# A change to a kernel

A Trainium2 kernel in raw Bass. Each change is traced through the code before it is run; then its result is given, and at the end why.

## The inputs

From the reference program:

~~~python
D_MODEL = 2048
BATCH = 1
SEQ = 256
DEPTH = 1
HEAD_DIM = 64
MIX_WIDTH = D_MODEL
A_WIDTH = MIX_WIDTH // 2
B_WIDTH = MIX_WIDTH - A_WIDTH
A_HEADS = A_WIDTH // HEAD_DIM
B_Q_HEADS = B_WIDTH // HEAD_DIM
B_KV_HEADS = max(1, B_Q_HEADS // 8)
B_GROUP = B_Q_HEADS // B_KV_HEADS
KV_B_WIDTH = B_KV_HEADS * HEAD_DIM
QKV_WIDTH = 3 * A_WIDTH + B_WIDTH + 2 * KV_B_WIDTH
DILATED_PATTERNS = ((128, 1), (512, 4), (2048, 16))
SWA_WINDOW = 128
BLOCK = 128
D_FF = ((8 * D_MODEL // 3 + 255) // 256) * 256
PLE_DIM = 256
ALIBI_MAX_BIAS = 8.0
EPS = 1e-6
kernel_name = 'hybrid_dilated_swa_macaron_layer'
_drawn_inputs = setup_inputs
def setup_inputs(seed: int = 0) -> dict:
    key = jax.random.key(seed)
    keys = jax.random.split(key, 32)
    ctr = [0]
    def nk():
        ctr[0] += 1
        return keys[ctr[0] - 1]
    def w(shape, fan_in):
        return jax.random.normal(nk(), (DEPTH,) + shape, jnp.float32) * (fan_in ** -0.5)
    def gain(n):
        return 1.0 + 0.05 * jax.random.normal(nk(), (DEPTH, n), jnp.float32)
    def small(shape, scale):
        return scale * jax.random.normal(nk(), (DEPTH,) + shape, jnp.float32)
    return {
        'x': jax.random.normal(nk(), (BATCH, SEQ, D_MODEL), jnp.float32),
        'p': jax.random.normal(nk(), (DEPTH, BATCH, SEQ, PLE_DIM), jnp.float32),
        'g_ffn1_pre': gain(D_MODEL),
        'w_ffn1_gate': w((D_MODEL, D_FF), D_MODEL),
        'w_ffn1_up': w((D_MODEL, D_FF), D_MODEL),
        'w_ffn1_down': w((D_FF, D_MODEL), D_FF),
        'g_ffn1_post': gain(D_MODEL),
        'g_mix_pre': gain(D_MODEL),
        'w_qkv': w((D_MODEL, QKV_WIDTH), D_MODEL),
        'b_qkv': small((QKV_WIDTH,), 0.02),
        'attn_sinks': small((B_KV_HEADS, B_GROUP), 1.0),
        'g_out_a': gain(A_WIDTH),
        'g_out_b': gain(B_WIDTH),
        'w_o': w((MIX_WIDTH, D_MODEL), MIX_WIDTH),
        'b_o': small((D_MODEL,), 0.02),
        'g_mix_post': gain(D_MODEL),
        'g_ffn2_pre': gain(D_MODEL),
        'w_ffn2_gate': w((D_MODEL, D_FF), D_MODEL),
        'w_ffn2_up': w((D_MODEL, D_FF), D_MODEL),
        'w_ffn2_down': w((D_FF, D_MODEL), D_FF),
        'g_ffn2_post': gain(D_MODEL),
        'g_ple_pre': gain(D_MODEL),
        'w_ple_gate': w((D_MODEL, D_MODEL), D_MODEL),
        'w_ple_proj': w((PLE_DIM, D_MODEL), PLE_DIM),
        'g_ple_post': gain(D_MODEL),
    }
def setup_inputs(seed=0):
    import zlib
    import numpy as np
    out = dict(_drawn_inputs(seed))
    spreads = {}
    factors = {'g_out_b': 2.67,
     'b_o': 4.583,
     'g_ffn2_pre': 2.939,
     'g_ffn2_post': 4.181,
     'g_ple_pre': 17.917,
     'g_out_a': 3.781,
     'g_ple_post': 3.139}
    for name, (base, spread) in spreads.items():
        noise = np.random.default_rng([zlib.crc32(name.encode()), seed]).standard_normal(out[name].shape)
        drawn = base * np.exp(spread * noise) if base else spread * noise
        out[name] = jnp.asarray(drawn.astype(out[name].dtype))
    for name, factor in factors.items():
        out[name] = (out[name] * factor).astype(out[name].dtype)
    return out
~~~

## The kernel

This version passes the check below. Parts that the changes do not touch are left out, as marked.

~~~python
from contextlib import ExitStack
import concourse.bass as bass
from concourse import mybir
F32 = mybir.dt.float32
F32R = mybir.dt.float32r
BF16 = mybir.dt.bfloat16
I32 = mybir.dt.int32
ALU = mybir.AluOpType
ACT = mybir.ActivationFunctionType
AX = mybir.AxisListType
P = 128
NB = 512
RING = 4
CPS = 2
EPS = 1e-6
HD = 64
# ... lines 17 to 19 left out
def layer_program(nc, x, p, g_ffn1_pre, w_ffn1_gate, w_ffn1_up, w_ffn1_down, g_ffn1_post,
# ... lines 21 to 23 left out
    _, S, D = x.shape
    F = w_ffn1_gate.shape[2]
    QKV = w_qkv.shape[2]
    PLE = p.shape[3]
    AW = g_out_a.shape[1]
    AH = AW // HD
    BH = attn_sinks.shape[1] * attn_sinks.shape[2]
    KVH = attn_sinks.shape[1]
    H = AH + BH
    T = S // P
    KC = D // P
    FC = F // P
    NBD = D // NB
    FB = F // NB
    CB = NB // P
    KS, FS = KC // CPS, FC // CPS
    QB, TAIL = QKV // NB, QKV % NB
# ... lines 41 to 43 left out
    head_slope = slope[1::2] + slope[0::2]
    S_FFN1 = 0
    S_DOWN1 = S_FFN1 + 2 * KS * FB
    S_QKV = S_DOWN1 + NBD * FS
    S_WO = S_QKV + (QB + 1) * KS
# ... lines 49 to 53 left out
    QH = 3 * AW
    KB = QH + BH * HD
    VB = KB + KVH * HD
    ZK, ZQ, ZKB = AW, 2 * AW, 2 * AW + BH * HD
    ZW = ZKB + KVH * HD
    QKV_BLOCKS = [(QH, NB), (KB, TAIL), (QH + NB, NB)] + [(part * AW + half * NB, NB)
                                                          for half in range(AW // NB) for part in range(3)]
    assert len(QKV_BLOCKS) == QB + 1 and sum(w for _, w in QKV_BLOCKS) == QKV
    B_QKV = 2 * FB + NBD
    B_WO = B_QKV + QB + 1
# ... lines 64 to 66 left out
    BPB = CB // CPS
    XU = KC // CPS
    U_X1 = 0
    U_H1 = U_X1 + XU
    U_MIX = U_H1 + BPB * FB
    U_O = U_MIX + XU
    U_X2 = U_O + XU
    U_H2 = U_X2 + XU
    U_P = U_H2 + BPB * FB
# ... lines 76 to 97 stand in the diff
        return w[0].rearrange("(c p) n -> p c n", p=P)
    with ExitStack() as ctx:
# ... lines 100 to 107 left out
        def sem(name):
            return ctx.enter_context(nc.semaphore(name))
# ... lines 110 to 112 left out
        x_high = sb("x_high", [P, KC, S], F32R)
        x_rest = sb("x_rest", [P, KC, S], F32R)
        resid = sb("resid", [P, T, D])
        branch = sb("branch", [P, T, D])
# ... lines 117 to 120 left out
        NG = 5
        G_FFN1, G_MIX, G_O, G_FFN2, G_PLE = (KC * k for k in range(NG))
        gain_in = branch[0:(NG - 1) * KC, 0, T * NB:T * NB + P]
        gain_T = sb("gain_T", [P, NG * KC])
# ... lines 125 to 128 left out
        rstd = sb("rstd", [P, NJOB, T])
# ... lines 130 to 139 left out
        bias_row = sb("bias_row", [P, QKV])
# ... lines 141 to 150 left out
        count_T = sb("count_T", [P, 3 * P])
        score = sb("score", [P, 2, 3 * P])
        prob = sb("prob", [P, 2, 3 * P])
        PTR = 4
        prob_T = sb("prob_T", [P, PTR, 3 * P])
# ... lines 156 to 173 left out
        bank = [ctx.enter_context(nc.psum_tensor(f"bank{i}", [P, NB], F32)) for i in range(8)]
        acc = [bank[0:2], bank[2:4]]
        turn = bank[4:8]
        w_landed = [sem(f"w_landed{k}") for k in range(RING)]
        w_high_done, w_rest_done, w_used = sem("w_high_done"), sem("w_rest_done"), sem("w_used")
        x_landed = [sem(f"x_landed{k}") for k in range(XU)]
# ... lines 180 to 186 stand in the diff
        gain_turned, gain_T_ready = sem("gain_turned"), sem("gain_T_ready")
        resid_ready = sem("resid_ready")
        turned = sem("turned")
        turn_high = sem("turn_high")
# ... lines 191 to 197 stand in the diff
        scored, scores_read, peak_found = sem("scored"), sem("scores_read"), sem("peak_found")
        peak_ready, prob_ready, prob_turned = sem("peak_ready"), sem("prob_ready"), sem("prob_turned")
        prob_T_a, prob_T_b = sem("prob_T_a"), sem("prob_T_b")
        weighed, o_ready = sem("weighed"), sem("o_ready")
        emb_ready, sig_ready, gated_ready = sem("emb_ready"), sem("sig_ready"), sem("gated_ready")
        def wait_prob_T(eng, h):
            if h < BH:
# ... lines 205 to 215 stand in the diff
            return 5 if pr < (PAIRS_B + PAIRS) // 2 else 8
        def blocks_for_values(h):
            if h < BH:
# ... lines 219 to 222 left out
        def _(sp):
            def load(n, k, src):
                if not (isinstance(n, int) and n < RING):
                    sp.wait_ge(w_rest_done, n - (RING - 1))
                sp.dma_start(raw[:, k, :, 0:src.shape[2]], src).then_inc(w_landed[k], 16)
# ... lines 228 to 253 left out
            for i, (col, width) in enumerate(QKV_BLOCKS):
                if i == 0:
                    load_block(S_QKV, w_qkv, RING, col)
# ... lines 257 to 271 stand in the diff
            sp.dma_start(p_sb[:], p[0, 0].rearrange("(t p) e -> p t e", p=P)).then_inc(p_landed, 16)
            for nb in range(NBD):
                load(S_PROJ + nb, nb, rows(w_ple_proj)[:, :, nb * NB:(nb + 1) * NB])
# ... lines 275 to 284 left out
        def _(pool):
# ... lines 286 to 316 left out
        def _(pe):
            def use_slot(n, k, high, rest, chunk, pair, first, last, width=NB):
                pe.wait_ge(w_rest_done, n + 1)
                for c in range(CPS):
                    for t in range(T):
                        o = pair[t][:, 0:width]
                        xh = high[:, chunk + c, t * P:(t + 1) * P]
                        xr = rest[:, chunk + c, t * P:(t + 1) * P]
                        nc.tensor.matmul(o, xh, w_high[:, k, c, 0:width], start=first and c == 0, stop=False)
                        nc.tensor.matmul(o, xh, w_rest[:, k, c, 0:width], start=False, stop=False)
                        ins = nc.tensor.matmul(o, xr, w_high[:, k, c, 0:width], start=False,
                                               stop=last and c == CPS - 1)
                ins.then_inc(w_used, 1)
            def turn_chunks(src, b):
                for c in range(CPS):
                    for t in range(T):
                        ins = nc.tensor.transpose(b[:, (c * T + t) * P:(c * T + t + 1) * P], src(t, c), ident[:])
                ins.then_inc(turned, 1)
            def turn_unit(src, u0, k, unit, sem_, need):
                pe.wait_ge(sem_, need)
                free = u0 + max(0, k - len(turn) + 1)
# ... lines 338 to 354 stand in the diff
                at = c * P if c < AW // P else ZQ + c * P - AW
                return z[:, t, at:at + P]
# ... lines 357 to 366 left out
            def turn_gains():
# ... lines 368 to 370 left out
                nc.tensor.transpose(turn[3][:, 0:n], gain_in, ident[0:n, 0:n]).then_inc(gain_turned, 1)
            def ffn(n0, b0, u_x, u_h, f):
                even, odd = acc[b0 % 2], acc[(b0 + 1) % 2]
                def turn_hidden(i):
                    pe.wait_ge(hidden_ready, f * FB + i)
                    pe.wait_ge(turn_rest, u_h - BPB + BPB * i)
# ... lines 377 to 385 stand in the diff
                x_block(n0 + KS, b0 + 1)
                if not f:
# ... lines 388 to 421 left out
            def turn_pair(pr):
                pe.wait_ge(z_ready, blocks_for_pair(pr))
# ... lines 424 to 429 stand in the diff
                if pr >= PAIRS_B:
                    for t in range(T):
                        ins = nc.tensor.transpose(pair_bank[:, S + t * P:S + (t + 1) * P],
                                                  z[:, t, ZK + at:ZK + at + P], ident[:])
                ins.then_inc(pair_turned, 1)
            def turn_count():
                pe.wait_ge(count_ready, 1)
                pe.wait_ge(pair_T_ready, 7)
                for c in range(3):
                    ins = nc.tensor.transpose(pair_bank[:, c * P:(c + 1) * P], count[:, c * P:(c + 1) * P], ident[:])
# ... lines 440 to 449 stand in the diff
                if g < BH:
# ... lines 451 to 468 stand in the diff
                wait_prob_T(pe, h)
                pe.wait_ge(z_ready, blocks_for_values(h))
                pe.wait_ge(ones_ready, 1)
                if h % 2 == 0 and h:
                    pe.wait_ge(o_ready, h // 2)
# ... lines 474 to 477 left out
                nc.tensor.matmul(o[1], w[:, P:2 * P], vals[:, 1, v, :], start=False, stop=True)
                nc.tensor.matmul(o[0], w[:, 2 * P:3 * P], vals[:, 0, v, :], start=True, stop=True
# ... lines 480 to 527 stand in the diff
                turn_unit(resid_chunk, U_PLE, k, k, resid_ready, R_PLE + k + 1)
            pe.wait_ge(p_landed, 16)
            pe.wait_ge(turn_rest, U_P)
            turn_chunks(lambda t, c: p_sb[:, t, c * P:(c + 1) * P], turn[len(turn) - 1])
            pe.wait_ge(turn_rest, U_PLE)
# ... lines 533 to 549 left out
        def _(act):
            def high(n, k):
                if isinstance(n, int) and n >= S_END:
                    return
                act.wait_ge(w_landed[k], 4 * n - 4 * k + 16)
                if not (isinstance(n, int) and n < RING):
                    act.wait_ge(w_used, n - (RING - 1))
                width = slot_width(n)
                nc.scalar.copy(w_high[:, k, :, 0:width], raw[:, k, :, 0:width]).then_inc(w_high_done, 1)
            def ahead(n, s0, count_, k0=0):
                for s in range(s0, s0 + count_):
                    high(n + s + RING, (k0 + s) % RING)
            def square(q, src, job, t, b):
                if not (isinstance(q, int) and q < 2):
                    act.wait_ge(squared, q - 1)
                nc.scalar.activation(junk[:, t % 2, :], src, ACT.Square, accum_out=stat[:, job, t, b]
                                     ).then_inc(squared, 1)
            def col(b):
# ... lines 568 to 579 stand in the diff
                    square(Q[job] + T * nb + t, resid[:, t, blk(nb)], job, t, col(nb))
# ... lines 581 to 587 stand in the diff
                        square_resid(job, k // BPB)
            def ffn(n0, b0, u_h, job):
                def silu(i):
                    act.wait_ge(w_used, n0 + KS + 2 * KS * i)
                    for t in range(T):
                        ins = nc.scalar.activation(silu_g[:, t, :], acc[b0 % 2][t][:], ACT.Silu,
                                                   scale=rstd[:, job, t:t + 1])
# ... lines 595 to 612 left out
            def down(n0, b0, job):
                for nb in range(NBD):
                    n = n0 + FS * nb
                    ahead(n, 0, FS - 1, FS * nb)
                    act.wait_ge(w_used, n + FS)
# ... lines 618 to 620 left out
            act.dma_start(gain1_in[:], g_ffn1_pre[0].rearrange("(c p) -> c p", p=P)).then_inc(gain1_landed, 16)
            act.wait_ge(ident_ready, 1)
# ... lines 623 to 629 stand in the diff
            for n, g in enumerate((g_mix_pre, None, g_ffn2_pre, g_ple_pre)):
                for src, at in [(g_out_a, 0), (g_out_b, AW // P)] if g is None else [(g, 0)]:
                    v = src[0].rearrange("(c p) -> c p", p=P)
                    act.dma_start(gain_in[n * KC + at:n * KC + at + v.shape[0], :], v).then_inc(gains_landed, 16)
# ... lines 634 to 638 left out
            def pair_out(pr):
                act.wait_ge(pair_turned, pr + 2)
                if pr >= 2:
                    act.wait_ge(scored, 2 * pr - 2)
                n = 1 if pr < PAIRS_B else 2
                nc.scalar.copy(qk_T[:, pr % 2, 0:n, :], pair_bank[:, 0:n * S].rearrange("p (n s) -> p n s", n=n)
                               ).then_inc(pair_T_ready, 1)
            def exps(g):
                act.wait_ge(peak_ready, g + 1)
                if g >= 2:
                    act.wait_ge(prob_turned, g - 1)
                nc.scalar.activation(prob[:, g % 2, 0:S], score[:, g % 2, 0:S], ACT.Exp,
                                     bias=neg_peak[:, g % 2, 1:2], scale=HD ** -0.5)
                if g < BH:
                    nc.scalar.activation(sink_e[:, g, :], neg_peak[:, g % 2, :], ACT.Exp, bias=sinks[:, g:g + 1])
                nc.scalar.activation(prob[:, g % 2, S:S + P], score[:, g % 2, S:S + P], ACT.Exp,
                                     bias=neg_peak[:, g % 2, 0:1], scale=HD ** -0.5).then_inc(prob_ready, 1)
            def prob_T_out(h):
# ... lines 657 to 707 stand in the diff
            act.wait_ge(turned, U_P + 1)
            nc.scalar.copy(p_high[:].rearrange("p c s -> p (c s)"), turn[len(turn) - 1][:]).then_inc(turn_high, 1)
            act.dma_start(ple_row[:], g_ple_post[:, :].to_broadcast([P, D])).then_inc(ple_row_landed, 16)
            for nb in range(NBD):
                act.wait_ge(w_used, S_PROJ + nb + 1)
                for t in range(T):
                    ins = nc.scalar.copy(emb[:, t, blk(nb)], acc[(B_PROJ + nb) % 2][t][:])
# ... lines 715 to 723 stand in the diff
                square_resid(J_PLE, nb)
            for nb in range(NBD):
                n = S_GATE + KS * nb
                ahead(n, 0 if nb else KS - RING, KS - 1 if nb else RING - 1)
                act.wait_ge(rstd_ready, J_PLE + 1)
                act.wait_ge(w_used, n + KS)
                if nb:
                    act.wait_ge(gated_ready, T * nb)
                for t in range(T):
                    ins = nc.scalar.activation(sig[:, t, :], acc[(B_GATE + nb) % 2][t][:], ACT.Sigmoid,
                                               scale=rstd[:, J_PLE, t:t + 1])
# ... lines 735 to 740 left out
        def _(dve):
# ... lines 742 to 746 left out
            def rest(n, k):
                if isinstance(n, int) and n >= S_END:
                    return
                dve.wait_ge(w_high_done, n + 1)
                width = slot_width(n)
                nc.vector.tensor_tensor(w_rest[:, k, :, 0:width], raw[:, k, :, 0:width],
                                        w_high[:, k, :, 0:width].bitcast(F32), ALU.subtract).then_inc(w_rest_done, 1)
            def ahead(n, s0, count_, k0=0):
                for s in range(s0, s0 + count_):
                    rest(n + s + RING, (k0 + s) % RING)
            def blk(b):
                return slice(b * NB, (b + 1) * NB)
            def reduce(job):
# ... lines 760 to 772 stand in the diff
                def update(k):
                    at = slice(k * UW, (k + 1) * UW)
# ... lines 775 to 778 left out
                    ins.then_inc(resid_ready, 1)
                return update
            def boundary(u0, gain, n0, update):
                dve.wait_ge(gain_T_ready, 2)
                update(0)
# ... lines 784 to 790 stand in the diff
                def gate_up(i):
                    dve.wait_ge(w_used, n0 + 2 * KS + 2 * KS * i)
# ... lines 793 to 819 left out
            def down(n0, b0, job, f):
                for nb in range(NBD):
# ... lines 822 to 830 left out
                    ins.then_inc(branch_ready, 1)
                    ahead(n, FS - 1, 1, FS * nb)
                dve.wait_ge(branch_ready, CREDIT + (2 * f + 1) * NBD)
                dve.wait_ge(rstd_ready, job + 1)
            nc.vector.memset(spare[:, 0:1], 0.0).then_inc(branch_ready, CREDIT)
            dve.wait_ge(gain_turned, 1)
# ... lines 837 to 843 stand in the diff
            down(S_DOWN1, 2 * FB, J_POST1, 0)
            boundary(U_MIX, G_MIX, S_QKV, add_branch(J_POST1))
            reduce(J_MIX)
            def project_out(i):
                col, width = QKV_BLOCKS[i]
                dve.wait_ge(w_used, S_QKV + KS * (i + 1))
# ... lines 850 to 892 left out
            def soften(g):
                dve.wait_ge(scored, g + 1)
# ... lines 895 to 901 stand in the diff
                nc.vector.reduce_max(peak[:, g % 2, 0:1], score[:, g % 2, S:S + P], axis=AX.X
                                     ).then_inc(peak_found, 1)
# ... lines 904 to 907 left out
                else:
                    ins = nc.vector.tensor_scalar(neg_peak[:, g % 2, :], peak[:, g % 2, :], -HD ** -0.5, None, ALU.mult)
                ins.then_inc(peak_ready, 1)
# ... lines 911 to 917 stand in the diff
                o = o_bank[:, 0:2 * T * VW].rearrange("p (n c) -> p n c", c=VW)
                if q < PAIRS_B:
# ... lines 920 to 922 left out
                    at = ZQ + q * P
                else:
                    step(nc.vector.reciprocal(denom[:], o[:, :, HD]))
                    at = (q - PAIRS_B) * P
                o4 = o_bank[:, 0:2 * T * VW].rearrange("p (h t c) -> p h t c", h=2, t=T)
                nc.vector.tensor_tensor(
# ... lines 929 to 953 stand in the diff
                    table_near()
                if L == L_HEAD + 5:
# ... lines 956 to 961 left out
                    table_a()
                if L == L_COUNT:
# ... lines 964 to 1022 stand in the diff
            reduce(J_IN2)
            ffn(S_FFN2, B_FFN2, U_H2, J_IN2, 1)
# ... lines 1025 to 1028 left out
            nc.vector.tensor_tensor(p_rest[:].rearrange("p c s -> p (c s)"), turn[len(turn) - 1][:],
                                    p_high[:].rearrange("p c s -> p (c s)").bitcast(F32), ALU.subtract
                                    ).then_inc(turn_rest, 1)
            for k in range(XU):
                if k + 1 < XU:
# ... lines 1034 to 1040 stand in the diff
            dve.wait_ge(ple_row_landed, 16)
            for nb in range(NBD):
                n = S_GATE + KS * nb
# ... lines 1044 to 1076 left out
~~~

## The check

Each version is built for the chip and then run in the instruction-level simulator with its race detector on. The run must end, and the outputs must be finite and agree with the reference within bounds. A version can fail by a data race, a semaphore race, a deadlock, NaN or inf, wrong values, a read of memory that it has not written, or a refusal by the build. The simulator fills memory that was never written with NaN and refuses most reads of bytes that still belong to an earlier tile.

## Change 1, to the kernel above

~~~diff
--- before.py
+++ after.py
@@ -76,22 +76,32 @@
     U_PLE = U_P + 1
     UW = NB // BPB
     O_UNITS = list(range(XU // 2, XU)) + list(range(XU // 2))
-    X_UNITS = list(range(XU))
     J_IN1, J_POST1, J_MIX, J_OB, J_OA, J_POSTM, J_IN2, J_POST2, J_PLE, J_POSTP = range(10)
     NJOB = 10
     OBLK = AW // NB
     squares = [T * (OBLK if j in (J_OA, J_OB) else NBD) for j in range(NJOB)]
     Q = [sum(squares[:j]) for j in range(NJOB + 1)]
-    R_MIX, R_O, R_X2, R_PLE, R_OUT = (XU * k for k in range(5))
+    R_MIX, R_X2, R_PLE, R_OUT = (XU * k for k in range(4))
     CREDIT = 2
+    HU = XU // 2
+    HALVES = [(0, 0), (1, 0), (0, 1), (1, 1)] + [(nb, half) for nb in range(2, NBD) for half in range(2)]
+    WO_SLOTS = ([(hb, k) for hb in (0, 1) for k in range(HU)] + [(hb, k) for hb in (2, 3) for k in range(HU, XU - 1)]
+                + [(hb, XU - 1) for hb in (2, 3)]
+                + [(hb, HU * HALVES[hb][1] + k) for hb in range(4, 2 * NBD) for k in range(HU)])
+    assert len(WO_SLOTS) == NBD * KS
+    HALF_FIRST = [[hb for hb, _ in WO_SLOTS].index(hb) for hb in range(2 * NBD)]
+    HALF_LAST = [max(j for j, slot in enumerate(WO_SLOTS) if slot[0] == hb) for hb in range(2 * NBD)]
     PAIRS_B, PAIRS = BH // 2, H // 2
     NSLOT = (QB + 1) * KS
+    L_END = NSLOT + NBD * KS
     L_KEYS = 2 * KS
     L_HEAD = L_KEYS + 2
     L_COUNT = L_KEYS + 4 * 5 + 3
-    G_TAIL = (NSLOT - L_HEAD) // 2
     G_VALS = BH + AH // 2
-    assert L_HEAD + 2 * (G_TAIL - 1) + 1 == NSLOT - 1 and G_TAIL - G_VALS < 4
+    WEIGH_AT = [L_HEAD + 2 * h + 2 for h in range(G_VALS)] + [NSLOT + d for d in (0, 1, 3, 3, 5, 6, 8, 10)]
+    PAIR_O_AT = [L_HEAD + 4 * q + 5 for q in range(G_VALS // 2)] + [NSLOT + d for d in (2, 4, 7, 11)]
+    O_TURN_AT = [NSLOT - KS + 1 + k for k in range(HU)] + [NSLOT + d for d in (3, 4, 7, 12)]
+    assert len(WEIGH_AT) == H and len(PAIR_O_AT) == PAIRS and len(O_TURN_AT) == XU
     def slot_width(n):
         return TAIL if isinstance(n, int) and S_QKV + KS <= n < S_QKV + 2 * KS else NB
     def rows(w):
@@ -180,7 +190,8 @@
         gain1_landed, gains_landed = sem("gain1_landed"), sem("gains_landed")
         sinks_landed, p_landed = sem("sinks_landed"), sem("p_landed")
         row_landed = [sem("row_landed0"), sem("row_landed1")]
-        bias_landed, mix_rows_landed = sem("bias_landed"), sem("mix_rows_landed")
+        bias_landed = sem("bias_landed")
+        bias_o_landed, gain_mix_landed = sem("bias_o_landed"), sem("gain_mix_landed")
         ple_row_landed, out_landed = sem("ple_row_landed"), sem("out_landed")
         pool_step, dve_step = sem("pool_step"), sem("dve_step")
         ident_ready, dist_ready = sem("ident_ready"), sem("dist_ready")
@@ -191,7 +202,7 @@
         turn_rest = sem("turn_rest")
         silu_ready, hidden_ready = sem("silu_ready"), sem("hidden_ready")
         squared, summed, rstd_ready = sem("squared"), sem("summed"), sem("rstd_ready")
-        biased, branch_ready = sem("biased"), sem("branch_ready")
+        half_out, branch_ready = sem("half_out"), sem("branch_ready")
         z_ready, ones_ready, swap_ready = sem("z_ready"), sem("ones_ready"), sem("swap_ready")
         count_ready, count_turned, count_T_ready = sem("count_ready"), sem("count_turned"), sem("count_T_ready")
         pair_turned, pair_T_ready = sem("pair_turned"), sem("pair_T_ready")
@@ -205,11 +216,9 @@
                 eng.wait_ge(prob_T_b, h + 1)
             else:
                 eng.wait_ge(prob_T_a, h - BH + 1)
-        pair_bank, o_bank = bank[6], bank[7]
-        def score_bank(g):
-            return bank[0] if g > G_TAIL and (g - G_TAIL) % 2 else bank[4]
-        def prob_bank(g):
-            return bank[1] if g > G_TAIL and (g - G_TAIL) % 2 else bank[5]
+        pair_bank, o_bank, score_bank, prob_bank = bank[6], bank[7], bank[4], bank[5]
+        def o_turn_bank(k):
+            return acc[B_WO % 2][k % 2] if k < HU else pair_bank
         def blocks_for_pair(pr):
             if pr < PAIRS_B:
                 return 2 if pr < PAIRS_B // 2 else 3
@@ -257,15 +266,9 @@
                     sp.wait_ge(w_used, S_QKV)
                     sp.dma_start(bias_row[:], b_qkv[:, :].to_broadcast([P, QKV])).then_inc(bias_landed, 16)
                 load_block(S_QKV + KS * i, w_qkv, KS, col, s0=0 if i else RING, width=width)
-            for nb in range(NBD):
-                for s in range(KS):
-                    if nb == 0 and s == RING:
-                        sp.wait_ge(z_ready, QB + 1)
-                        sp.dma_start(bias_row[:, 0:D], b_o[:, :].to_broadcast([P, D])).then_inc(mix_rows_landed, 16)
-                        sp.dma_start(bias_row[:, D:2 * D], g_mix_post[:, :].to_broadcast([P, D])
-                                     ).then_inc(mix_rows_landed, 16)
-                    c = CPS * O_UNITS[s]
-                    load(S_WO + KS * nb + s, s % RING, rows(w_o)[:, c:c + CPS, nb * NB:(nb + 1) * NB])
+            for j, (hb, k) in enumerate(WO_SLOTS):
+                nb, c = HALVES[hb][0], CPS * O_UNITS[k]
+                load(S_WO + j, j % RING, rows(w_o)[:, c:c + CPS, nb * NB:(nb + 1) * NB])
             ffn(S_FFN2, w_ffn2_gate, w_ffn2_up)
             down(S_DOWN2, w_ffn2_down, g_ffn2_post, 2 * NBD)
             sp.wait_ge(w_used, S_PROJ - FS + 1)
@@ -338,17 +341,17 @@
                 if free:
                     pe.wait_ge(turn_rest, free)
                 turn_chunks(lambda t, c: src(t, CPS * unit + c), turn[k % len(turn)])
-            def lead_block(n0, b, u0, turn_k, units=X_UNITS, turned_before=0, width=NB):
+            def lead_block(n0, b, u0, turn_k, turned_before=0):
                 for k in range(turned_before, 2):
                     turn_k(k)
                 for s in range(KS):
                     pe.wait_ge(turn_rest, u0 + s + 1)
-                    use_slot(n0 + s, s % RING, x_high, x_rest, CPS * units[s], acc[b % 2], s == 0, s == KS - 1, width)
+                    use_slot(n0 + s, s % RING, x_high, x_rest, CPS * s, acc[b % 2], s == 0, s == KS - 1)
                     if s + 2 < KS and s + 2 >= turned_before:
                         turn_k(s + 2)
-            def x_block(n0, b, units=X_UNITS, width=NB):
+            def x_block(n0, b):
                 for s in range(KS):
-                    use_slot(n0 + s, s % RING, x_high, x_rest, CPS * units[s], acc[b % 2], s == 0, s == KS - 1, width)
+                    use_slot(n0 + s, s % RING, x_high, x_rest, CPS * s, acc[b % 2], s == 0, s == KS - 1)
             def resid_chunk(t, c):
                 return resid[:, t, c * P:(c + 1) * P]
             def o_chunk(t, c):
@@ -377,9 +380,9 @@
                     for j in range(BPB):
                         turn_chunks(lambda t, c: hidden[:, t, (CPS * j + c) * P:(CPS * j + c + 1) * P], turn[j])
                 if f:
-                    pe.wait_ge(biased, T * (NBD - 1))
+                    pe.wait_ge(half_out, T * (2 * NBD - 1))
                     lead_block(n0, b0, u_x, lambda k: turn_unit(resid_chunk, u_x, k, k, resid_ready, R_X2 + k + 1))
-                    pe.wait_ge(biased, T * NBD)
+                    pe.wait_ge(half_out, T * 2 * NBD)
                 else:
                     lead_block(n0, b0, u_x, turn_x)
                     pe.wait_ge(gain_T_ready, 1)
@@ -424,6 +427,8 @@
                 pe.wait_ge(pair_T_ready, pr + 1)
                 if pr == 6:
                     pe.wait_ge(count_T_ready, 1)
+                if pr == PAIRS - 1:
+                    pe.wait_ge(turn_rest, U_O + HU + 2)
                 at = ZQ + pr * P if pr < PAIRS_B else (pr - PAIRS_B) * P
                 for t in range(T):
                     ins = nc.tensor.transpose(pair_bank[:, t * P:(t + 1) * P], z[:, t, at:at + P], ident[:])
@@ -440,10 +445,7 @@
                 ins.then_inc(count_turned, 1)
             def scores(g):
                 pe.wait_ge(pair_T_ready, g // 2 + 2)
-                if g > G_TAIL:
-                    pe.wait_ge(scores_read, g - 1)
-                    pe.wait_ge(z_ready, QB + 1)
-                elif g:
+                if g:
                     pe.wait_ge(scores_read, g)
                 lo = HD * (g % 2)
                 q = qk_T[lo:lo + HD, (g // 2) % 2, 0, :]
@@ -451,18 +453,15 @@
                     k = kb_T[lo:lo + HD, (g // (BH // KVH) + g) % 2, :]
                 else:
                     k = qk_T[lo:lo + HD, (g // 2) % 2, 1, :]
-                b = score_bank(g)
+                b = score_bank
                 nc.tensor.matmul(b[:, 0:S], q[:, P:S], k, start=True, stop=True)
                 nc.tensor.matmul(b[:, S:S + P], q[:, 0:P], k[:, 0:P], start=True, stop=True).then_inc(scored, 1)
             def turn_prob(h):
                 pe.wait_ge(prob_ready, h + 1)
-                if h > G_TAIL:
-                    if h > G_TAIL + 1:
-                        wait_prob_T(pe, h - 2)
-                elif h:
+                if h:
                     wait_prob_T(pe, h - 1)
                 for c in range(3):
-                    ins = nc.tensor.transpose(prob_bank(h)[:, c * P:(c + 1) * P],
+                    ins = nc.tensor.transpose(prob_bank[:, c * P:(c + 1) * P],
                                               prob[:, h % 2, c * P:(c + 1) * P], ident[:])
                 ins.then_inc(prob_turned, 1)
             def weigh(h):
@@ -480,48 +479,62 @@
                                  ).then_inc(weighed, 1)
             def turn_mix(k):
                 turn_unit(resid_chunk, U_MIX, k, k, resid_ready, R_MIX + k + 1)
+            def turn_o(k):
+                pe.wait_ge(o_ready, 2 * (k + 1))
+                if k < 2:
+                    pe.wait_ge(z_ready, QB)
+                elif k < HU:
+                    pe.wait_ge(turn_rest, U_O + k - 1)
+                elif k == HU:
+                    pe.wait_ge(pair_T_ready, PAIRS)
+                elif k == HU + 2:
+                    pe.wait_ge(pair_T_ready, PAIRS + 1)
+                else:
+                    pe.wait_ge(turn_rest, U_O + k)
+                turn_chunks(lambda t, c: o_chunk(t, CPS * O_UNITS[k] + c), o_turn_bank(k))
             turn_mix(0)
             turn_mix(1)
-            for L in range(NSLOT):
-                i, s = divmod(L, KS)
-                if i == 0:
-                    pe.wait_ge(turn_rest, U_MIX + s + 1)
-                if i >= 2 and s == 0:
-                    pe.wait_ge(z_ready, i - 1)
-                use_slot(S_QKV + L, s % RING, x_high, x_rest, CPS * s, acc[(B_QKV + i) % 2], s == 0, s == KS - 1,
-                         QKV_BLOCKS[i][1])
+            for L in range(L_END):
+                if L < NSLOT:
+                    i, s = divmod(L, KS)
+                    if i == 0:
+                        pe.wait_ge(turn_rest, U_MIX + s + 1)
+                    if i >= 2 and s == 0:
+                        pe.wait_ge(z_ready, i - 1)
+                    use_slot(S_QKV + L, s % RING, x_high, x_rest, CPS * s, acc[(B_QKV + i) % 2], s == 0, s == KS - 1,
+                             QKV_BLOCKS[i][1])
+                else:
+                    j = L - NSLOT
+                    hb, k = WO_SLOTS[j]
+                    if j == HALF_FIRST[hb]:
+                        if hb == 0:
+                            pe.wait_ge(turn_rest, U_O + HU)
+                        elif hb == 1:
+                            pe.wait_ge(z_ready, QB + 1)
+                        else:
+                            pe.wait_ge(half_out, T * (hb - 1))
+                    pe.wait_ge(turn_rest, U_O + k + 1)
+                    use_slot(S_QKV + L, j % RING, x_high, x_rest, CPS * k, acc[(B_WO + hb) % 2],
+                             j == HALF_FIRST[hb], j == HALF_LAST[hb])
                 if L + 2 < XU:
                     turn_mix(L + 2)
-                g = (L - L_HEAD) // 2
                 if L == L_KEYS:
                     turn_shared_keys()
-                elif L >= L_HEAD and L % 2 == 0:
-                    if 0 < g <= G_VALS:
-                        weigh(g - 1)
-                    scores(g)
-                elif L > L_KEYS:
-                    if g >= 0:
-                        turn_prob(g)
-                    if (L - L_KEYS) % 4 == 1:
-                        turn_pair((L - L_KEYS) // 4)
-                    if L == L_COUNT:
-                        turn_count()
-            for g in range(G_TAIL, H + 3):
-                if g < H:
-                    if g // 2 * 2 + 1 == g and g // 2 + 1 < PAIRS:
-                        turn_pair(g // 2 + 1)
-                    scores(g)
-                if G_TAIL < g <= H:
-                    turn_prob(g - 1)
-                weigh(g - 3)
-            def turn_o(k):
-                turn_unit(o_chunk, U_O, k, O_UNITS[k], resid_ready, R_O + k + 1)
-            pe.wait_ge(o_ready, PAIRS)
-            lead_block(S_WO, B_WO, U_O, turn_o, O_UNITS)
-            for nb in range(1, NBD):
-                if nb >= 2:
-                    pe.wait_ge(biased, T * (nb - 1))
-                x_block(S_WO + KS * nb, B_WO + nb, O_UNITS)
+                for h in range(H):
+                    if L == WEIGH_AT[h]:
+                        weigh(h)
+                    if L == L_HEAD + 2 * h:
+                        scores(h)
+                    if L == L_HEAD + 2 * h + 1:
+                        turn_prob(h)
+                for pr in range(PAIRS):
+                    if L == L_KEYS + 4 * pr + 1:
+                        turn_pair(pr)
+                if L == L_COUNT:
+                    turn_count()
+                for k in range(XU):
+                    if L == O_TURN_AT[k]:
+                        turn_o(k)
             ffn(S_FFN2, B_FFN2, U_X2, U_H2, 1)
             down(S_DOWN2, B_FFN2 + 2 * FB, U_H2, 1)
             def turn_ple(k):
@@ -568,12 +581,12 @@
                 return slice(b, b + 1)
             def blk(b):
                 return slice(b * NB, (b + 1) * NB)
-            def x_unit(u0, k, unit, gain):
+            def x_unit(u0, k, gain, b=None):
+                b = b or turn[k % len(turn)]
                 act.wait_ge(turned, u0 + k + 1)
                 for c in range(CPS):
-                    ch = CPS * unit + c
-                    ins = nc.scalar.activation(x_high[:, ch, :], turn[k % len(turn)][:, c * S:(c + 1) * S],
-                                               ACT.Copy, scale=gain_T[:, gain + ch:gain + ch + 1])
+                    ins = nc.scalar.activation(x_high[:, CPS * k + c, :], b[:, c * S:(c + 1) * S], ACT.Copy,
+                                               scale=gain_T[:, gain + c:gain + c + 1])
                 ins.then_inc(turn_high, 1)
             def square_resid(job, nb):
                 for t in range(T):
@@ -581,7 +594,7 @@
             def boundary(u0, gain, n0, job):
                 act.wait_ge(gain_T_ready, 2)
                 for k in range(XU):
-                    x_unit(u0, k, k, gain)
+                    x_unit(u0, k, gain + CPS * k)
                     if k >= RING:
                         high(n0 + k, k % RING)
                     if k % BPB == 1:
@@ -623,7 +636,7 @@
             nc.scalar.activation(spare[:, 2:3], ident[:, 0:1], ACT.Silu)
             act.wait_ge(gain_T_ready, 1)
             for k in range(XU):
-                x_unit(U_X1, k, k, G_FFN1)
+                x_unit(U_X1, k, G_FFN1 + CPS * k)
                 high(k, k % RING)
                 if k % BPB == 1:
                     square_resid(J_IN1, k // BPB)
@@ -657,51 +670,51 @@
                 act.wait_ge(prob_turned, h + 1)
                 if h >= PTR:
                     act.wait_ge(weighed, h - PTR + 1)
-                nc.scalar.copy(prob_T[:, h % PTR, :], prob_bank(h)[:, 0:3 * P]).then_inc(prob_T_b, 1)
+                nc.scalar.copy(prob_T[:, h % PTR, :], prob_bank[:, 0:3 * P]).then_inc(prob_T_b, 1)
             def square_o(job, b, t):
                 at = (ZQ if job == J_OB else 0) + b * NB
                 square(Q[job] + T * b + t, z[:, t, at:at + NB], job, t, col(b))
             act.wait_ge(sinks_landed, 16)
-            for L in range(NSLOT):
+            for L in range(L_END):
                 if L >= KS - RING:
                     high(S_QKV + L + RING, L % RING)
-                g = (L - L_HEAD) // 2
+                if L == NSLOT:
+                    act.wait_ge(z_ready, QB + 1)
+                    act.dma_start(bias_row[:, 0:D], b_o[:, :].to_broadcast([P, D])).then_inc(bias_o_landed, 16)
+                if L == NSLOT + RING:
+                    act.dma_start(bias_row[:, D:2 * D], g_mix_post[:, :].to_broadcast([P, D])
+                                  ).then_inc(gain_mix_landed, 16)
                 if L == L_KEYS:
                     act.wait_ge(pair_turned, 1)
                     nc.scalar.copy(kb_T[:].rearrange("p a s -> p (a s)"), pair_bank[:]).then_inc(pair_T_ready, 1)
-                elif L >= L_HEAD and L % 2 == 0:
-                    exps(g)
-                elif L > L_KEYS:
-                    if 0 <= g < BH:
-                        prob_T_out(g)
-                    if (L - L_KEYS) % 4 == 1:
-                        pair_out((L - L_KEYS) // 4)
+                for h in range(H):
+                    if L == L_HEAD + 2 * h:
+                        exps(h)
+                    if L == L_HEAD + 2 * h + 1 and h < BH:
+                        prob_T_out(h)
+                for pr in range(PAIRS):
+                    if L == L_KEYS + 4 * pr + 1:
+                        pair_out(pr)
+                for k in range(XU):
+                    if L == O_TURN_AT[k]:
+                        x_unit(U_O, k, G_O + CPS * O_UNITS[k], o_turn_bank(k))
                 for m in range(T * OBLK):
-                    if L == L_HEAD + 2 * BH + 3 + 2 * m:
-                        act.wait_ge(o_ready, BH // 2)
+                    if L == PAIR_O_AT[PAIRS_B - 1] + 2 + 2 * m:
+                        act.wait_ge(o_ready, PAIRS_B)
                         square_o(J_OB, m // T, m % T)
-            for g in range(G_TAIL, H):
-                if g // 2 * 2 + 1 == g and g // 2 + 1 < PAIRS:
-                    pair_out(g // 2 + 1)
-                exps(g)
-                if g == G_TAIL + 1:
+                if L == PAIR_O_AT[G_VALS // 2 - 1] + 3:
                     act.wait_ge(o_ready, G_VALS // 2)
                     for t in range(T):
                         square_o(J_OA, 0, t)
-            act.wait_ge(o_ready, PAIRS)
-            for t in range(T):
-                square_o(J_OA, 1, t)
-            for k in range(XU):
-                x_unit(U_O, k, O_UNITS[k], G_O)
-                if k >= RING:
-                    high(S_WO + k, k % RING)
-            for nb in range(NBD):
-                n = S_WO + KS * nb
-                ahead(n, 0 if nb else KS - RING, KS - 1 if nb else RING - 1)
-                for t in range(T):
-                    act.wait_ge(biased, T * nb + t + 1)
-                    square(Q[J_POSTM] + T * nb + t, branch[:, t, blk(nb)], J_POSTM, t, col(nb))
-                ahead(n, KS - 1, 1)
+                if L == PAIR_O_AT[PAIRS - 1]:
+                    act.wait_ge(o_ready, PAIRS)
+                    for t in range(T):
+                        square_o(J_OA, 1, t)
+                for hb, (nb, half) in enumerate(HALVES):
+                    if half and L == NSLOT + HALF_LAST[hb]:
+                        for t in range(T):
+                            act.wait_ge(half_out, T * hb + t + 1)
+                            square(Q[J_POSTM] + T * nb + t, branch[:, t, blk(nb)], J_POSTM, t, col(nb))
             boundary(U_X2, G_FFN2, S_FFN2, J_IN2)
             ffn(S_FFN2, B_FFN2, U_H2, J_IN2)
             down(S_DOWN2, B_FFN2 + 2 * FB, J_POST2)
@@ -715,9 +728,9 @@
                 ins.then_inc(emb_ready, 1)
                 high(S_GATE + nb, nb)
                 if nb >= 2:
-                    x_unit(U_PLE, nb - 2, nb - 2, G_PLE)
+                    x_unit(U_PLE, nb - 2, G_PLE + CPS * (nb - 2))
             for k in range(2, XU):
-                x_unit(U_PLE, k, k, G_PLE)
+                x_unit(U_PLE, k, G_PLE + CPS * k)
                 if k >= RING:
                     high(S_GATE + k, k % RING)
             for nb in range(NBD):
@@ -760,13 +773,13 @@
                 dve.wait_ge(squared, Q[job + 1])
                 nc.vector.reduce_sum(ssum[:, job, :], stat[:, job, :, 0:squares[job] // T], axis=AX.X
                                      ).then_inc(summed, 1)
-            def x_rest_unit(u0, k, unit, gain):
+            def x_rest_unit(u0, k, gain, b=None):
+                b = b or turn[k % len(turn)]
                 dve.wait_ge(turn_high, u0 + k + 1)
                 for c in range(CPS):
-                    ch = CPS * unit + c
                     ins = nc.vector.scalar_tensor_tensor(
-                        out=x_rest[:, ch, :], in0=turn[k % len(turn)][:, c * S:(c + 1) * S],
-                        scalar=gain_T[:, gain + ch:gain + ch + 1], in1=x_high[:, ch, :].bitcast(F32),
+                        out=x_rest[:, CPS * k + c, :], in0=b[:, c * S:(c + 1) * S],
+                        scalar=gain_T[:, gain + c:gain + c + 1], in1=x_high[:, CPS * k + c, :].bitcast(F32),
                         op0=ALU.mult, op1=ALU.subtract)
                 ins.then_inc(turn_rest, 1)
             def add_branch(job):
@@ -784,7 +797,7 @@
                 for k in range(XU):
                     if k + 1 < XU:
                         update(k + 1)
-                    x_rest_unit(u0, k, k, gain)
+                    x_rest_unit(u0, k, gain + CPS * k)
                     if k >= RING:
                         rest(n0 + k, k % RING)
             def ffn(n0, b0, u_h, job, f):
@@ -837,7 +850,7 @@
             nc.vector.tensor_copy(gain_T[:, 0:KC], bank[2][:, 0:KC]).then_inc(gain_T_ready, 1)
             dve.wait_ge(gain_T_ready, 1)
             for k in range(XU):
-                x_rest_unit(U_X1, k, k, G_FFN1)
+                x_rest_unit(U_X1, k, G_FFN1 + CPS * k)
                 rest(k, k % RING)
             reduce(J_IN1)
             ffn(S_FFN1, 0, U_H1, J_IN1, 0)
@@ -895,7 +908,7 @@
                 if g >= 2:
                     dve.wait_ge(prob_ready, g - 1)
                 nc.vector.scalar_tensor_tensor(out=score[:, g % 2, :], in0=(dist_b if g < BH else dist_a)[:],
-                                               scalar=-head_slope[g] * HD ** 0.5, in1=score_bank(g)[:, 0:3 * P],
+                                               scalar=-head_slope[g] * HD ** 0.5, in1=score_bank[:, 0:3 * P],
                                                op0=ALU.mult, op1=ALU.add).then_inc(scores_read, 1)
                 dve.wait_ge(scores_read, g + 1)
                 nc.vector.reduce_max(peak[:, g % 2, 1:2], score[:, g % 2, 0:S], axis=AX.X)
@@ -911,7 +924,7 @@
             def prob_T_out(h):
                 dve.wait_ge(prob_turned, h + 1)
                 dve.wait_ge(weighed, h - PTR + 1)
-                nc.vector.tensor_tensor(prob_T[:, h % PTR, :], prob_bank(h)[:, 0:3 * P], count_T[:], ALU.mult
+                nc.vector.tensor_tensor(prob_T[:, h % PTR, :], prob_bank[:, 0:3 * P], count_T[:], ALU.mult
                                         ).then_inc(prob_T_a, 1)
             def pair_o(q):
                 dve.wait_ge(weighed, 2 * (q + 1))
@@ -929,25 +942,40 @@
                     z[:, :, at:at + P].rearrange("p t (h d) -> p h t d", h=2), o4[:, :, :, 0:HD],
                     denom[:].rearrange("p (h t) -> p h t", h=2).unsqueeze(3).to_broadcast([P, 2, T, HD]), ALU.mult
                     ).then_inc(o_ready, 1)
-            def scale_o(k):
-                unit = O_UNITS[k]
-                job = J_OA if unit < XU // 2 else J_OB
-                at = unit * UW if unit < XU // 2 else ZQ - AW + unit * UW
+            def half_block_out(hb):
+                nb, half = HALVES[hb]
+                dve.wait_ge(w_used, S_WO + HALF_LAST[hb] + 1)
+                if half == 0:
+                    dve.wait_ge(bias_o_landed, 16)
+                else:
+                    dve.wait_ge(rstd_ready, J_OA + 1)
+                    dve.wait_ge(half_out, T * (HALVES.index((nb, 0)) + 1))
                 for t in range(T):
-                    ins = nc.vector.tensor_scalar(z[:, t, at:at + UW], z[:, t, at:at + UW], rstd[:, job, t:t + 1],
-                                                  None, ALU.mult)
-                ins.then_inc(resid_ready, 1)
-            for L in range(NSLOT):
+                    nc.vector.scalar_tensor_tensor(
+                        out=branch[:, t, blk(nb)], in0=acc[(B_WO + hb) % 2][t][:],
+                        scalar=rstd[:, J_OA if half else J_OB, t:t + 1],
+                        in1=branch[:, t, blk(nb)] if half else bias_row[:, blk(nb)],
+                        op0=ALU.mult, op1=ALU.add).then_inc(half_out, 1)
+            def gain_mix(nb):
+                dve.wait_ge(gain_mix_landed, 16)
+                for t in range(T):
+                    if nb == NBD - 1 and t == T - 1:
+                        reduce(J_POSTM)
+                    dve.wait_ge(squared, Q[J_POSTM] + T * nb + t + 1)
+                    ins = nc.vector.tensor_tensor(branch[:, t, blk(nb)], branch[:, t, blk(nb)],
+                                                  bias_row[:, D + nb * NB:D + (nb + 1) * NB], ALU.mult)
+                ins.then_inc(branch_ready, 1)
+            for L in range(L_END):
                 i, s = divmod(L, KS)
-                g = (L - L_HEAD) // 2
-                if L >= L_HEAD:
-                    if L % 2 == 0:
-                        soften(g)
-                    else:
-                        if g >= 2 and g % 2 == 0 and g <= G_VALS:
-                            pair_o(g // 2 - 1)
-                        if g >= BH:
-                            prob_T_out(g)
+                for h in range(H):
+                    if L == L_HEAD + 2 * h:
+                        soften(h)
+                for q in range(PAIRS):
+                    if L == PAIR_O_AT[q]:
+                        pair_o(q)
+                for h in range(BH, H):
+                    if L == L_HEAD + 2 * h + 1:
+                        prob_T_out(h)
                 if L == KS:
                     table_b()
                 if L == L_HEAD + 1:
@@ -964,59 +992,27 @@
                     dve.wait_ge(count_turned, 1)
                     step(nc.vector.tensor_copy(count_T[:], pair_bank[:, 0:3 * P]))
                     nc.vector.memset(spare[:, 1:2], 0.0).then_inc(count_T_ready, 1)
-                if L == L_HEAD + 2 * BH + 4 + 2 * T * OBLK:
+                if L == PAIR_O_AT[PAIRS_B - 1] + 4 + 2 * T * OBLK:
                     reduce(J_OB)
-                if L == L_HEAD + 2 * BH + 6 + 2 * T * OBLK:
-                    dve.wait_ge(rstd_ready, J_OB + 1)
-                    dve.wait_ge(o_ready, PAIRS_B)
-                    for k in range(XU // 2):
-                        scale_o(k)
-                if s == KS - 1:
+                if L == PAIR_O_AT[PAIRS - 1] + 2:
+                    reduce(J_OA)
+                if L < NSLOT and s == KS - 1:
                     if i == 0:
                         dve.wait_ge(rstd_ready, J_MIX + 1)
                         dve.wait_ge(bias_landed, 16)
                     project_out(i)
+                for hb in range(2 * NBD):
+                    if L == NSLOT + HALF_LAST[hb]:
+                        half_block_out(hb)
+                for hb, (nb, half) in enumerate(HALVES):
+                    if half and nb < NBD - 1 and L == NSLOT + HALF_LAST[hb] + 3:
+                        gain_mix(nb)
                 if L >= KS - RING:
                     rest(S_QKV + L + RING, s % RING)
-            for g in range(G_TAIL, H + 3):
-                if g < H:
-                    soften(g)
-                if G_TAIL < g <= H:
-                    prob_T_out(g - 1)
-                if g % 2 == 0:
-                    pair_o((g - 4) // 2)
-            reduce(J_OA)
-            x_rest_unit(U_O, 0, O_UNITS[0], G_O)
-            x_rest_unit(U_O, 1, O_UNITS[1], G_O)
-            dve.wait_ge(rstd_ready, J_OA + 1)
-            dve.wait_ge(o_ready, PAIRS)
-            for k in range(2, XU):
-                if k + XU // 2 - 2 < XU:
-                    scale_o(k + XU // 2 - 2)
-                x_rest_unit(U_O, k, O_UNITS[k], G_O)
-                if k >= RING:
-                    rest(S_WO + k, k % RING)
-            dve.wait_ge(mix_rows_landed, 32)
-            def gain_mix(nb, last):
-                for t in range(T):
-                    if last and t == T - 1:
-                        reduce(J_POSTM)
-                    dve.wait_ge(squared, Q[J_POSTM] + T * nb + t + 1)
-                    ins = nc.vector.tensor_tensor(branch[:, t, blk(nb)], branch[:, t, blk(nb)],
-                                                  bias_row[:, D + nb * NB:D + (nb + 1) * NB], ALU.mult)
-                ins.then_inc(branch_ready, 1)
-            for nb in range(NBD):
-                n = S_WO + KS * nb
-                for s in range(0 if nb else KS - RING, KS):
-                    if nb and s == 3:
-                        gain_mix(nb - 1, False)
-                    if s == KS - 1:
-                        dve.wait_ge(w_used, n + KS)
-                        for t in range(T):
-                            nc.vector.tensor_tensor(branch[:, t, blk(nb)], acc[(B_WO + nb) % 2][t][:],
-                                                    bias_row[:, blk(nb)], ALU.add).then_inc(biased, 1)
-                    rest(n + s + RING, s % RING)
-            gain_mix(NBD - 1, True)
+                for k in range(XU):
+                    if L == O_TURN_AT[k]:
+                        x_rest_unit(U_O, k, G_O + CPS * O_UNITS[k], o_turn_bank(k))
+            gain_mix(NBD - 1)
             dve.wait_ge(branch_ready, CREDIT + 2 * NBD)
             dve.wait_ge(rstd_ready, J_POSTM + 1)
             boundary(U_X2, G_FFN2, S_FFN2, add_branch(J_POSTM))
@@ -1034,7 +1030,7 @@
                     update(k + 1)
                 if k < RING:
                     rest(S_GATE + k, k)
-                x_rest_unit(U_PLE, k, k, G_PLE)
+                x_rest_unit(U_PLE, k, G_PLE + CPS * k)
                 if k >= RING:
                     rest(S_GATE + k, k % RING)
             reduce(J_PLE)
~~~

### Trace

**Step 1. The diff in order.**
- Constants: resid_ready bases lose R_O. HALVES, WO_SLOTS, WEIGH_AT, PAIR_O_AT and O_TURN_AT arrive.
- Semaphores: mix_rows_landed splits into bias_o_landed and gain_mix_landed. biased becomes half_out.
- Banks: score is 4, prob 5, pair 6, o 7. o_turn_bank is acc[B_WO%2] or pair_bank.
- SP: w_o is loaded in WO_SLOTS order; the row DMAs leave SP.
- PE: lead_block/x_block lose units. FFN2 waits on half_out. turn_pair(15) gains a turn_rest wait. turn_o is rewritten. One loop runs to L_END.
- ACT: x_unit takes gain offset and bank. Row DMAs, late attention, O units and POSTM squares move into the loop.
- DVE: x_rest_unit likewise. scale_o and its waits go. half_block_out and gain_mix enter the loop.

**Step 2. Numbers.** T=2, KS=XU=8, HU=4, NBD=4, BH=16, H=32, PAIRS=16, NSLOT=72, L_END=104, L_HEAD=18, G_VALS=24. WEIGH_AT is 20..66 by 2, then 72,73,75,75,77,78,80,82. PAIR_O_AT is 23..67 by 4, then 74,76,79,83. O_TURN_AT is 65..68, then 75,76,79,84. HALF_FIRST is 0,4,8,11,16,20,24,28; HALF_LAST is 3,7,14,15,19,23,27,31. The lengths are 32, 16 and 8, so the asserts hold.

**Step 3. Do weights and activations agree?** x_unit writes x_high chunk CPS*k with the gain of O_UNITS[k]. use_slot reads CPS*k, and SP loads rows CPS*O_UNITS[k]. Half 0 has k 0..3, units 4..7, the B columns; half 1 is A. rstd is per token, which is the output partition, so scaling after the matmul is the same product. `J_OA if half else J_OB` matches.

**Step 4. Is x_high overwritten too early?** Chunk k is last read by QKV block 8 at L=64+k. turn_o(k) is issued at L=65+k, after it, and ACT waits `turned, u0+k+1`. The Trainium skill's TensorE page has matmuls complete in program order, so the wait covers that read. Units 4..7 come later still.

**Step 5. Banks 2 and 3.** B_WO=35, so o_turn_bank(0..3) is banks 2,3,2,3. QKV block 7 lay there, and `z_ready, QB` (8) shows it read. k=2 waits turn_rest U_O+1 and k=3 waits U_O+2, so each earlier unit in that bank is read. hb 0 uses acc[1] after turn_rest U_O+4. hb 1 uses acc[0] after z_ready 9. hb 2 waits half_out 2, hb 3 waits 4, and hb 7 waits 12, each the count after hb-2 was read. FFN2's waits of 14 and 16 free both pairs.

**Step 6. pair_bank shared by turn_o and turn_pair.** turn_pair(14) is at L=73, and pair_out(14) raises pair_T_ready to 16, for which turn_o(4) at 75 waits. turn_o(5) at 76 waits turn_rest U_O+5. turn_pair(15) at 77 waits U_O+6. turn_o(6) at 79 waits pair_T_ready 17. turn_o(7) at 84 waits U_O+7. Each overwrite follows the last reader.

**Step 7. Can the loops deadlock?** At L=75 PE runs the slot, weigh(26), weigh(27), turn_prob(28), turn_o(4). weigh(26) needs o_ready 13 from pair_o(12), at DVE L=74. That needs weighed 26, from PE L=73. DVE prob_T_out(28) needs weighed 25, done at PE 72. weigh(28) at 77 needs o_ready 14, from pair_o(13) at 76, which needs weighed 28, from PE 75. weigh(30) at 80 needs o_ready 15, from DVE 79, which needs weighed 30, from PE 78. pair_o(15) at 83 follows weigh(31) at 82. turn_o(7) at 84 then has o_ready 16. w_rest for slot L comes from DVE at L-4, and ACT high at L needs only PE slot L. No cycle appears.

**Step 8. Squares and the branch rows.** OB squares sit at L=53,55,57,59 and reduce(J_OB) at 63. OA squares sit at 70 and 83 and reduce(J_OA) at 85. POSTM squares at 86, 87, 95, 103 run nb 0,1,2,3, matching `Q[J_POSTM] + T*nb + t`. gain_mix at 89, 90, 98 and after the loop waits on them, which orders its overwrite behind ACT's read.

**Step 9. bias_row.** ACT issues the b_o DMA after z_ready 9, when project_out has read the old row. Half 0 waits `bias_o_landed, 16`, and gain_mix waits for its own row. Each DMA has its own semaphore, so neither count can be met by the other.

**Step 10. Which waits went with scale_o?** The removed block had `dve.wait_ge(rstd_ready, J_OB + 1)` before any read of rstd[:, J_OB]. The new first reader is half_block_out(0), at L=75:
`scalar=rstd[:, J_OA if half else J_OB, t:t + 1]`.
Its half 0 arm waits only `w_used, S_WO+4` and `bias_o_landed, 16`. The rstd_ready wait is in the else arm. Does anything else cover J_OB? On DVE the only earlier printed rstd_ready wait in this loop is `J_MIX + 1` = 3, at L=7; J_OB needs 4. The next is `J_OA + 1` = 5, at L=86, after hb 0 (75) and hb 1 (79).

**Step 11. Could the order arrive indirectly?** reduce(J_OB) at L=63 increments summed, and another engine turns ssum into rstd. Neither the printed PE loop nor the printed ACT loop computes rstd or waits for rstd_ready or summed between L=63 and 79. So w_used, the ACT-issued b_o DMA, turn_high and weighed carry nothing of it. DVE's reduce has no wait after summed. The pool body is left out; it is the likely writer, and no visible signal from pool other than rstd_ready reaches DVE after L=63. The architecture page of the Trainium skill says engines synchronize only through semaphores. The twelve-slot distance probably makes the value right in time, but it is no order: the write of rstd[:, 3, :] and DVE's read at hb 0 are unordered.

**Step 12. half 1's in-place read of branch.** hb 2 waits half_out 2, hb 3 waits 4, hb 5 waits 10, each the count after its half 0 on the same engine. This read after write is covered. The operands are one PSUM tensor, one SBUF tensor and a pointer scalar, with fp32 output, which is legal.

**Step 13. Weighing.** Banks, counts, values and progress hold where printed. The one open place is rstd[:, J_OB, :] read by half_block_out(0) and (1) without `rstd_ready` at 4. The race detector should report it unless an unseen line orders it. The forecast is a data race between the rstd writer and DVE.

Verdict before the run: it fails with a data race (chance of passing: 10 in 100).

### Result

The version failed with a data race.

~~~text
RaceCondition: Single-core race (core 0)
READ(rstd_63) without proper synchronization with prior op WRITE(rstd_63) which is Pool instruction #23, but this READ is only synchronized with Pool instructions through #21.
Prior Instruction I-1518 :  PL TensorTensor wait:S[pool_step]>=6 out=[dt.float32@rstd_63_set+6:[[20, 128], [1, 2]]] in=[dt.float32@msq_62_set+6:[[20, 128], [1, 2]], dt.float32@minus_half_64_set:[[2, 128], [1, 2]]] op=AluOpType.pow  update:S[rstd_ready]++1
Current Instruction I-9744 : DVE TensorScalarPtr wait:S[bias_o_landed]>=16 out=[dt.float32@branch_55_set:[[4096, 128], [1, 512]]] in=[dt.float32@bank2_set:[[512, 128], [1, 512]], dt.float32@rstd_63_set+6:[[20, 128], [1, 1]], dt.float32@bias_row_70_set:[[4352, 128], [1, 512]]] op0=AluOpType.mult reverse0=False op1=AluOpType.add reverse1=False apply_transpose=False is_tensor_scalar_addr=False is_scalar_tensor_tensor=True is_tensor_tensor_scan=False negate_second_output=False  update:S[half_out]++1
~~~

## Trying a fix

Steps 10 and 11 found this. DVE I-9744 reads `rstd` at +6, which is T*J_OB, waiting on `bias_o_landed`; Pool's I-1518, instruction #23, writes those columns, but DVE is synchronized only through #21. The half 0 arm needs `rstd_ready` at `J_OB + 1`.

~~~diff
--- before.py
+++ after.py
@@ -948,4 +948,5 @@
                 if half == 0:
                     dve.wait_ge(bias_o_landed, 16)
+                    dve.wait_ge(rstd_ready, J_OB + 1)
                 else:
                     dve.wait_ge(rstd_ready, J_OA + 1)
~~~

The I-1518 write itself raises `rstd_ready`, so a count of 4 orders it before both reads, at L=75 and L=79. DVE issued `reduce(J_OB)` at L=63, before it waits, so the wait should close no cycle. It adds no semaphore and no space. The half 1 arm already waits for 5. What remains is a second fault in the new loop that the first report hid; the traced banks and counts make that less likely. Chance of passing: 85 in 100.

The patched version passed the check.

The run confirms that one wait in the half 0 arm suffices in the simulator; the patched version was not run on a chip. The try rests on the Pool body, which is left out, to bring `rstd_ready` to 4 with this write; the pass bears that out in the simulator. The patch cures the fault and keeps the whole change. The wait is needed at hb 0 and repeats for hb 1, 4 and 6, where `rstd_ready` has already reached 4. Waiting once before the first `half_block_out` would do as well.

## Why change 1 failed

Pool and DVE run in parallel, and the Trainium skill's architecture page lets only semaphores order them; the message applies that rule to `rstd`. Before the change, one `rstd_ready` wait stood in front of the `scale_o` calls for the B units, so the column was written before DVE read it.

On a chip the order is equally absent. The reduce at L=63 precedes the read at L=75 by twelve slots, so a stale value is possible but unlikely (not run).

The trace in hindsight. The forecast of a data race was right. Step 10 decided it, and step 11 looked for an indirect order. The message settles step 11's doubt about the left-out Pool body: Pool writes the column, and DVE had not synchronized with that write. The deciding steps 10 and 11 hold. The waits that step 7 counts in `weigh` and `pair_o` are printed, but other lines of both functions are left out; the patched version's pass supports its conclusion in the simulator.

To carry over. When a change removes a block and moves its use of a value computed on another engine elsewhere, check that every new read of that value, in each branch that makes one, is still ordered after the write by semaphores, through a wait in the branch or before it.
